# A change to a kernel

A Trainium2 kernel in Tile for eight cores. Each change is traced through the code before it is run; then its result is given, and at the end why.

## The inputs

From the reference program:

~~~python
D_MODEL = 1024
BATCH = 1
SEQ = 512
DEPTH = 2
GRID_W = 64
CTX_LEN = 256
NORM_EPS = 1e-6
MLA_HEADS = 8
MLA_Q_RANK = 256
MLA_KV_RANK = 128
MLA_NOPE = 64
MLA_ROPE = 32
MLA_V = 64
MLA_WIDTH = MLA_HEADS * MLA_V
ROPE_BASE = 10000.0
Q_BLOCK = 128
POOL_WINDOWS = (2, 4, 8, 16)
POOL_WIDTH = 512
POOL_GROUP = POOL_WIDTH // len(POOL_WINDOWS)
GLA_HEADS = 4
GLA_DK = 64
GLA_DV = 128
GLA_KW = GLA_HEADS * GLA_DK
GLA_WIDTH = GLA_HEADS * GLA_DV
GLA_GATE_RANK = 16
GLA_TAU = 16.0
GLA_CHUNK = 64
N_BRANCH = 3
IN_NAMES = ('mla_q', 'mla_kv', 'mla_kr', 'mla_gate', 'pool_x', 'pool_gate',
            'gla_q', 'gla_k', 'gla_v', 'gla_af', 'gla_ab', 'gla_gate', 'merge')
IN_SIZES = (MLA_Q_RANK, MLA_KV_RANK, MLA_ROPE, MLA_WIDTH, POOL_WIDTH, POOL_WIDTH,
            GLA_KW, GLA_KW, GLA_WIDTH, GLA_GATE_RANK, GLA_GATE_RANK, GLA_WIDTH, N_BRANCH * D_MODEL)
D_IN = sum(IN_SIZES)
kernel_name = 'hybrid_mla_pool_gla_prefix_dit'
~~~

The reference program's inputs, by name, type and shape, before any split over the cores:

~~~text
x: bfloat16 [1, 512, 1024]
c: bfloat16 [1, 1024]
ctx: bfloat16 [1, 256, 1024]
c_ctx: bfloat16 [1024]
mod_w: bfloat16 [2, 1024, 3072]
mod_b: bfloat16 [2, 3072]
pre_norm: bfloat16 [2, 1024]
post_norm: bfloat16 [2, 1024]
w_in: bfloat16 [2, 1024, 6592]
mla_q_norm: bfloat16 [2, 256]
mla_w_uq: bfloat16 [2, 256, 768]
mla_kv_norm: bfloat16 [2, 128]
mla_w_ukv: bfloat16 [2, 128, 1024]
pool_w: bfloat16 [2, 4, 128, 128]
pool_scale: bfloat16 [2, 512]
gla_af_w2: bfloat16 [2, 16, 256]
gla_af_b: bfloat16 [2, 256]
gla_ab_w2: bfloat16 [2, 16, 256]
gla_ab_b: bfloat16 [2, 256]
gla_norm: bfloat16 [2, 128]
w_branch_mla: bfloat16 [2, 512, 1024]
w_branch_pool: bfloat16 [2, 512, 1024]
w_branch_gla: bfloat16 [2, 512, 1024]
w_out: bfloat16 [2, 1024, 1024]
~~~

## The kernel

This version passes the check below. Parts that the changes do not touch are left out, as marked.

~~~python
import numpy as np
import ml_dtypes
import concourse.bass as bass
from concourse import mybir
F32 = mybir.dt.float32
BF = mybir.dt.bfloat16
AF = mybir.ActivationFunctionType
OP = mybir.AluOpType
AX = mybir.AxisListType
GROUPS = [list(range(8))]
EPS = 1e-6
WINDOWS = (2, 4, 8, 16)
SEQ_F = [("c", i) for i in range(4)] + [("x", i) for i in range(8)]
SEQ_B = [("c", 3 - i) for i in range(4)] + [("x", 7 - i) for i in range(8)]
def input_shard_spec():
    return {"mod_w": (None, None, ("core_a", "core_b", "hbm"))}
def _bf(a):
    return np.ascontiguousarray(a).astype(ml_dtypes.bfloat16)
def _tile_of(kind, chunk):
    return (chunk // 2 if kind == "x" else 4 + chunk // 2), chunk % 2
def _constants():
    c = {}
    c["ident"] = _bf(np.eye(128))
    t = np.arange(128)[:, None]
    i = np.arange(128)[None, :]
    same = (t // 64 == i // 64).astype(np.float64)
    tl = t % 64
    il = i % 64
    cf = same * ((tl <= il).astype(float) - (tl <= 31)) / 16.0
    cb = same * ((tl >= il).astype(float) - (tl >= 32)) / 16.0
    c["cum"] = _bf(np.stack([cf, cb], 1))
    mf = same * (tl <= il)
    mb = same * (tl >= il)
    c["mask"] = _bf(np.stack([mf, mb], 1))
    bm = np.zeros((128, 2, 6, 12))
    for d, seq in enumerate((SEQ_F, SEQ_B)):
        for s in range(1, 12):
            for which, (kind, ch) in (("prev", seq[s - 1]), ("cur", seq[s])):
                tt, h = _tile_of(kind, ch)
                first_half = (which == "cur") if d == 0 else (which == "prev")
                lo = 64 * h + (0 if first_half else 32)
                bm[lo:lo + 32, d, tt, s] += 1.0 / 16.0
    c["bnd"] = _bf(bm)
    band = np.zeros((8, 128, 1280))
    rc = np.zeros((8, 128, 384))
    for core in range(8):
        g, e = core // 2, core % 2
        w = WINDOWS[g]
        for L, ntile, own, off, roff in ((512, 4, 256, 0, 0), (256, 2, 128, 1024, 256)):
            tok = np.arange(L)
            q = own * e + np.arange(own)
            lo = np.clip(q - w // 2, 0, L)
            hi = np.clip(q + w // 2, 0, L)
            cnt = hi - lo
            m = ((tok[:, None] >= lo) & (tok[:, None] < hi)).astype(float)
            m -= cnt * (tok[:, None] == q)
            m = m.reshape(ntile, 128, own).transpose(1, 0, 2).reshape(128, ntile * own)
            band[core, :, off:off + ntile * own] = m
            rc[core, :, roff:roff + own] = 1.0 / cnt
    c["band"] = _bf(band)
# ... lines 61 to 68 left out
    for half in range(2):
        sl = slice(256 * half, 256 * half + 256)
        cst[half, 0:64, 0:256] = np.tile(cos[sl].T, (2, 1))
        cst[half, 64:128, 0:256] = np.tile(sin[sl].T, (2, 1))
# ... lines 73 to 75 left out
    sgn = np.tile(np.concatenate([-np.ones(8), np.ones(8)]), 2)
    c["csM"] = np.stack([cos, sin * sgn], 1).reshape(512, 64).astype(np.float32)
    return c
def kernel(tc, ins, outs):
    nc = tc.nc
    pid = nc.partition_id()
    e = pid % 2
    g = pid // 2
    out = outs[0]
    K = {n: nc.inline_tensor(v, name="cst_" + n) for n, v in _constants().items()}
    V, S, P = nc.vector, nc.scalar, nc.gpsimd
    chain = {}
    class _T:
        transpose = nc.tensor.transpose
        @staticmethod
        def matmul(o, **kw):
            ins_ = nc.tensor.matmul(o, **kw)
            prev = chain.get(o.name)
            if prev is not None:
                tc.add_manual_dep(ins_.ins, prev.ins.name, mybir.DependencyInfo(mybir.DependencyClass.NoSync, mybir.DependencyReason.DATA), reason="bank order")
            chain[o.name] = ins_
            return ins_
    T = _T
    NOSYNC = mybir.DependencyInfo(mybir.DependencyClass.NoSync, mybir.DependencyReason.DATA)
    SYNC = mybir.DependencyInfo(mybir.DependencyClass.Sync, mybir.DependencyReason.DATA)
    def act(o, i, f, **kw):
        return S.activation(o, i, f, **kw)
    nmark = [0]
    def mark(src):
        nmark[0] += 1
        m = cp.tile([1, 2], src.dtype, name=f"mk{nmark[0]}")
        return P.tensor_copy(m[:], src)
    def behind(ins_, other, how=None):
        tc.add_manual_dep(ins_.ins, other.ins.name, NOSYNC if how is None else how, reason="issue order")
        return ins_
    def load(q, after=None, **kw):
        d = q.dma_start(**kw)
        if after is not None:
            tc.add_manual_dep(d.ins, after.ins.name, SYNC, reason="dma pacing")
        return d
    def xchg(dst, src, stream, **pat):
        with tc.collective(replica_groups=GROUPS, shared_outs=[dst], sems=1, stream=stream) as cc:
            (recv,) = cc.sems
            inc = cc.remote_dma_broadcast_einops(dst, src, remote_sem=recv, **pat)
            cc.wait_inc(recv, inc, acquire=[dst])
    import contextlib
    with contextlib.ExitStack() as es:
        cp = es.enter_context(tc.sbuf_pool(name="cp", bufs=1))
        wp = es.enter_context(tc.sbuf_pool(name="wp", bufs=1))
        w2 = es.enter_context(tc.sbuf_pool(name="w2", bufs=1))
        w3 = es.enter_context(tc.sbuf_pool(name="w3", bufs=2))
        pp = es.enter_context(tc.psum_pool(name="pp", bufs=8))
        def ps():
            return pp.tile([128, 512], F32, name="ps", tag="ps")
        def psb():
            return pp.tile([128, 1024], BF, name="psb", tag="ps")
        stA = cp.tile([16, 128], BF, name="stA")
        stC = cp.tile([20, 128], BF, name="stC")
        stB = cp.tile([22, 128], BF, name="stB")
        ident = cp.tile([128, 128], BF, name="ident")
        xb = w2.tile([96, 1024], BF, name="xb", tag="xhi")
        modw = [None, None]
        modw[0] = wp.tile([128, 8, 384], BF, name="modw", tag="wg")
# ... lines 139 to 141 left out
        nc.sync.dma_start(out=stA[8:16], in_=ins["c_ctx"].rearrange("(k f) -> k f", f=128))
        nc.scalar.dma_start(out=xb[0:64], in_=ins["x"][0, bass.ds(pid * 64, 64), :])
        nc.scalar.dma_start(out=xb[64:96], in_=ins["ctx"][0, bass.ds(pid * 32, 32), :])
        nc.scalar.dma_start(out=stB[16:22], in_=ins["mod_b"].rearrange("l (j f) -> l j f", f=128)[:, bass.ds(pid * 3, 3), :])
        mw0 = ins["mod_w"][0].rearrange("(k p) c -> p k c", p=128)
        nc.sync.dma_start(out=modw[0][:, 0:4], in_=mw0[:, 0:4])
# ... lines 148 to 150 left out
        W = {}
        def weights_a(l, after, after2=None):
            d = W[l] = {}
            wv = wi[l].rearrange("(k p) c -> p k c", p=128)
            d["wv"] = wv
            d["lr"] = wp.tile([128, 8, 480], BF, name="wlr")
            load(nc.sync, after, out=d["lr"][:, 0:4, 0:416], in_=wv[:, 0:4, 0:416])
            if l == 0:
                vu_half(0, 0, None)
            load(nc.sync, after2 or after, out=d["lr"][:, :, 448:480], in_=wv[:, :, 2976:3008])
            load(nc.sync, after2 or after, out=d["lr"][:, 4:8, 0:416], in_=wv[:, 4:8, 0:416])
            P.memset(d["lr"][:, :, 416:448], 0.0)
        def weights_s(l, after):
            d = W[l]
            d["w2"] = wp.tile([97, 128], BF, name="gw2")
# ... lines 166 to 170 left out
            raw = d["raw"] = wp.tile([128, 2, 192], BF, name="uqraw")
            for kk in range(2):
                load(nc.sync, after, out=raw[:, kk], in_=ins["mla_w_uq"][l, 128 * kk:128 * kk + 128, bass.ds(g * 192, 192)])
            d["ukv"] = wp.tile([128, 2, 128], BF, name="wukv")
            for a in range(2):
                load(nc.sync, after, out=d["ukv"][:, a, :].rearrange("p (h f) -> p h f", h=2), in_=ins["mla_w_ukv"][l, :, bass.ds(g * 256, 256)].rearrange("p (h a f) -> p a h f", h=2, a=2)[:, a])
        def weights_g(l, after, js):
            d = W[l]
            if "g" not in d:
                d["g"] = wp.tile([128, 8, 3, 128], BF, name="wg", tag="wg")
            for j in js:
                load(nc.sync, after, out=d["g"][:, :, j, :], in_=d["wv"][:, :, bass.ds(g * 128 + (416, 1440, 3008)[j], 128)])
        def weights_q(l, after):
            d = W[l]
            d["qk"] = wp.tile([128, 8, 3, 64], BF, name="wqk")
            for j, base in enumerate((2208, 1952)):
                load(nc.sync, after, out=d["qk"][:, :, j, :], in_=d["wv"][:, :, bass.ds(g * 64 + base, 64)])
        def prep_uq(l, after):
            d = W[l]
            raw = d["raw"]
            d["uq"] = wp.tile([128, 2, 2, 128], BF, name="wuq")
            rv = raw[:].rearrange("p k (h f) -> p k h f", h=2)
            for kk in range(2):
                behind(P.tensor_copy(d["uq"][:, kk, 0, :].rearrange("p (h f) -> p h f", h=2), rv[:, kk, :, 0:64]), after)
                behind(P.tensor_copy(d["uq"][:, kk, 1, 0:64].rearrange("p (h f) -> p h f", h=2), rv[:, kk, :, 64:96]), after)
                vw = rv[:, kk, :, 64:96].rearrange("p h (a q f) -> p h a q f", a=2, q=2)
                vo = d["uq"][:, kk, 1, 64:128].rearrange("p (h a q f) -> p h a q f", h=2, a=2, q=2)
                behind(P.tensor_scalar(out=vo[:, :, :, 0, :], in0=vw[:, :, :, 1, :], scalar1=-1.0, scalar2=None, op0=OP.mult), after)
                behind(P.tensor_copy(out=vo[:, :, :, 1, :], in_=vw[:, :, :, 0, :]), after)
        def vu_half(l, j, after):
            d = W[l]
            if "vu" not in d:
                d["vu"] = wp.tile([128, 8, 256], BF, name="wvu")
            load(nc.sync, after, out=d["vu"][:, :, 128 * j:128 * j + 128], in_=d["wv"][:, :, bass.ds(g * 128 + (2464, 928)[j], 128)])
        def weights_v(l, after):
            d = W[l]
            wv = d["wv"]
            if l == 1:
                vu_half(l, 0, after)
                vu_half(l, 1, after)
            d["pw"] = wp.tile([128, 128], BF, name="wpool")
            load(nc.sync, after, out=d["pw"][:], in_=ins["pool_w"][l, bass.ds(g, 1), :, :].rearrange("a p f -> (a p) f"))
        def weights_m(l, after):
            d = W[l]
            d["m"] = wp.tile([128, 8, 3, 128], BF, name="wm")
            for j in range(3):
                load(nc.sync, after, out=d["m"][:, :, j, :], in_=d["wv"][:, :, bass.ds(pid * 128 + 3520 + 1024 * j, 128)])
        def weights_c(l, after):
            d = W[l]
            d["br"] = wp.tile([128, 3, 4, 128], BF, name="wbr")
            for j, nm in enumerate(("w_branch_mla", "w_branch_pool", "w_branch_gla")):
                load(nc.sync, after, out=d["br"][:, j], in_=ins[nm][l, :, bass.ds(pid * 128, 128)].rearrange("(k p) c -> p k c", p=128))
        def weights_d(l, after):
            d = W[l]
            d["o"] = wp.tile([128, 8, 1024], BF, name="wo", tag="wo")
            wov = ins["w_out"][l].rearrange("(k p) c -> p k c", p=128)
            for h in range(4):
                load(nc.sync, after, out=d["o"][:, 2 * h:2 * h + 2], in_=wov[:, 2 * h:2 * h + 2])
        ones = cp.tile([128, 128], BF, name="ones")
        P.memset(ones[:], 1.0)
        eps = cp.tile([128, 1], F32, name="eps")
        P.memset(eps[:], EPS)
        eps64 = cp.tile([128, 1], F32, name="eps64")
# ... lines 234 to 236 left out
        vecA = cp.tile([128, 16], F32, name="vecA")
        V.tensor_copy(vecA[:], pst[:, 0:16])
        th = cp.tile([128, 16], F32, name="th")
        V.tensor_scalar(out=th[:], in0=vecA[:, 0:16], scalar1=-80.0, scalar2=None, op0=OP.max)
# ... lines 241 to 243 left out
        sl2 = cp.tile([128, 16], F32, name="sl2")
        V.tensor_tensor(out=sl2[:], in0=th[:], in1=vecA[:, 0:16], op=OP.mult)
        sc = cp.tile([128, 8, 2, 2], BF, name="sc")
        sl2v = sl2[:].rearrange("p (s k) -> p k s", s=2)
        V.tensor_copy(sc[:, :, 0, :], sl2v)
        V.tensor_tensor(out=sc[:, :, 1, :], in0=sl2v, in1=sc[:, :, 0, :], op=OP.subtract)
        def row_factor(pss, o):
            act(o, pss, AF.Ln, bias=eps[:])
            act(o, o, AF.Exp, scale=-0.5)
        xT = cp.tile([128, 8, 96], BF, name="xT")
        PIECES = ((0, 4), (4, 6), (6, 8))
        sqx = [cp.tile([128, b - a, 96], BF, name=f"sqx{a}") for a, b in PIECES]
        x1 = [cp.tile([128, b - a, 96], F32, name=f"x1{a}") for a, b in PIECES]
        def flat(t):
            return t.rearrange("p k t -> p (k t)")
        def mean_sq(o, i):
            for k in range(*PIECES[i]):
                T.matmul(o, lhsT=ones[:], rhs=sqx[i][:, k - PIECES[i][0], :], start=(k == 0), stop=(k == 7))
        rsB = cp.tile([128, 96], F32, name="rsB")
# ... lines 263 to 270 left out
        vec = cp.tile([128, 22], F32, name="vec")
        V.tensor_copy(vec[:], pst2[:, 0:22])
        modA = cp.tile([128, 2, 24, 2], F32, name="modA")
        mm = [None, None]
        def mod_layer(l):
            pm = ps()
            for t in range(3):
                for k in range(8):
                    T.matmul(pm[:, 4 * t:4 * t + 4], lhsT=modw[l][:, k, 128 * t:128 * t + 128], rhs=sc[:, k].rearrange("p h s -> p (h s)"), start=(k == 0), stop=(k == 7))
            mine = cp.tile([128, 3, 2], F32, name=f"modm{l}")
            pmv = pm[:, 0:12].rearrange("p (t h s) -> p t h s", h=2, s=2)
            V.tensor_tensor(out=mine[:], in0=pmv[:, :, 0, :], in1=vec[:, 16 + 3 * l:19 + 3 * l].unsqueeze(2).to_broadcast([128, 3, 2]), op=OP.add)
            V.tensor_tensor(out=mine[:], in0=pmv[:, :, 1, :], in1=mine[:], op=OP.add)
            mm[l] = mine
            xchg(modA[:, l].rearrange("p (r t) s -> p r (t s)", t=3), mine[:].rearrange("p t s -> p (t s)"), f"mod{l}", repeat="R p f -> S p R f")
        vaug = cp.tile([128, 6, 2, 128], BF, name="vaug")
        P.memset(vaug[:], 1.0)
        def warm(n, after=None):
            pw = ps()
            for _ in range(n):
                r = T.matmul(pw[:], lhsT=ident[:], rhs=vaug[:, 0:2].rearrange("p t h f -> p (t h f)"), start=True, stop=True)
                if after is not None:
                    behind(r, after)
        mod_layer(0)
        pss0 = ps()
# ... lines 296 to 303 left out
        gain = cp.tile([96, 2, 384], BF, name="gain")
        load(nc.sync, m0, out=gain[:, :, 0:256], in_=ins["mla_q_norm"][:, :].partition_broadcast(96))
        load(nc.sync, m0, out=gain[:, :, 256:384], in_=ins["mla_kv_norm"][:, :].partition_broadcast(96))
        csM = cp.tile([64, 2, 32], F32, name="csM")
        load(nc.sync, m0, out=csM[:].rearrange("p a f -> p (a f)"), in_=K["csM"][bass.ds(pid * 64, 64), :])
        cum = cp.tile([128, 2, 128], BF, name="cum")
        bnd = cp.tile([128, 2, 6, 12], BF, name="bnd")
        msk = cp.tile([128, 2, 128], BF, name="msk")
        band = cp.tile([128, 1280], BF, name="band")
        rc = cp.tile([128, 384], F32, name="rc")
        csT = cp.tile([128, 384], F32, name="csT")
        pair = cp.tile([128, 128], F32, name="pair")
        def consts_b(after):
            load(nc.sync, after, out=csT[:], in_=K["csT"][bass.ds(e, 1), :, :].rearrange("a p f -> (a p) f"))
            load(nc.sync, after, out=cum[:], in_=K["cum"][:])
            load(nc.sync, after, out=bnd[:], in_=K["bnd"][:])
        def consts_c(after):
            load(nc.sync, after, out=band[:], in_=K["band"][bass.ds(pid, 1), :, :].rearrange("a p f -> (a p) f"))
            load(nc.sync, after, out=rc[:], in_=K["rc"][bass.ds(pid, 1), :, :].rearrange("a p f -> (a p) f"))
            load(nc.sync, after, out=pair[:], in_=K["pair"][:])
        later_memsets = []
        vecC = cp.tile([128, 20], F32, name="vecC")
        zb = cp.tile([96, 481], BF, name="zb")
        later_memsets.append((zb[:], 0.0))
        later_memsets.append((zb[:, 480:481], 1.0))
        lrT = cp.tile([128, 4, 96], BF, name="lrT")
        later_memsets.append((lrT[:], 0.0))
        every = [cp.tile([128, 8, 4, 96], BF, name=f"every{i}") for i in range(2)]
        lr = cp.tile([128, 8, 4, 96], BF, name="lr")
        qT = [cp.tile([97, 384], BF, name=f"qT{h}") for h in range(2)]
        kT = [cp.tile([97, 768], BF, name=f"kT{h}") for h in range(2)]
        for h in range(2):
            later_memsets.append((kT[h][96:97, :], 1.0))
        kte = cp.tile([128, 6, 128], BF, name="kte")
        kto = cp.tile([128, 6, 128], BF, name="kto")
        later_memsets.append((kte[:], 0.0))
        later_memsets.append((kto[:], 0.0))
        Ush = cp.tile([128, 12, 128], F32, name="Ush")
        later_memsets.append((Ush[:, 0, :], 0.0))
        mx = cp.tile([128, 2, 3, 2], F32, name="mx")
        later_memsets.append((mx[:], -3.0e38))
        ybuf = [cp.tile([128, 8, 384], BF, name=f"yb{j}") for j in range(3)]
        mT = cp.tile([128, 8, 96], BF, name="mT")
        def rstd_of(ss, o):
            act(o, ss, AF.Ln, bias=eps[0:96, :])
            act(o, o, AF.Exp, scale=-0.5)
        E40 = float(np.exp(40.0))
        SCL = 96.0 ** -0.5
        junk = w2.tile([128, 1024], BF, name="junk")
        def sigmoid(o, z, t, after=None):
            r = act(t, z, AF.Exp, scale=-1.0)
            if after is not None:
                behind(r, after)
            V.tensor_scalar(out=t, in0=t, scalar1=1.0e30, scalar2=None, op0=OP.min)
            act(t, t, AF.Ln, bias=1.0)
            act(o, t, AF.Exp, scale=-1.0)
        for l in range(2):
            w = W[l]
            last = l == 1
            nq = 256 if last else 384
            qtiles = 2 if last else 3
            nt = 64 if last else 96
            md = modA[:, l]
            scg = w2.tile([128, 8, 2], F32, name="scg")
            V.scalar_tensor_tensor(out=scg[:], in0=md[:, 8:16, :], scalar=1.0, in1=vec[:, 8 * l:8 * l + 8].unsqueeze(2).to_broadcast([128, 8, 2]), op0=OP.add, op1=OP.mult)
            hT = w2.tile([128, 8, 96], BF, name="hT")
            hm = [w2.tile([128, b - a, 96], F32, name=f"hm{a}", tag=f"hm{a}") for a, b in PIECES]
            SEG = ((0, 64), (64, 96))
            k0_ = lambda i, a: slice(a[0] - PIECES[i][0], a[1] - PIECES[i][0])
            def scale_x(E_, i, ks):
                for s, (a, b) in enumerate(SEG):
                    E_.tensor_tensor(out=hm[i][:, k0_(i, ks), a:b], in0=x1[i][:, k0_(i, ks), a:b], in1=scg[:, ks[0]:ks[1], s:s + 1].to_broadcast([128, ks[1] - ks[0], b - a]), op=OP.mult)
            def row_x(E_, i, ks):
                return E_.tensor_tensor(out=hm[i][:, k0_(i, ks), :], in0=hm[i][:, k0_(i, ks), :], in1=rsB[:].unsqueeze(1).to_broadcast([128, ks[1] - ks[0], 96]), op=OP.mult)
            def shift_x(E_, i, ks):
                r = []
                for s, (a, b) in enumerate(SEG):
                    r.append(E_.tensor_tensor(out=hT[:, ks[0]:ks[1], a:b], in0=hm[i][:, k0_(i, ks), a:b], in1=md[:, ks[0]:ks[1], s:s + 1].to_broadcast([128, ks[1] - ks[0], b - a]), op=OP.add))
                return r
            def affine(i, k):
                for s, (a, b) in enumerate(SEG):
                    act(hT[:, k, a:b], x1[i][:, k - PIECES[i][0], a:b], AF.Identity, scale=scg[:, k, s:s + 1], bias=md[:, k, s:s + 1])
            def send_h(hf, src):
                xchg(every[hf][:], hT[:, 4 * hf:4 * hf + 4, :], f"h{hf}", repeat="R p k f -> S p R k f")
                return mark(src)
            mh = []
            if l == 0:
# ... lines 391 to 399 left out
                for a in later_memsets:
                    behind(P.memset(*a), mh[1])
            else:
                row_factor(pss[:, 0:96], rsB[:])
                scale_x(V, 0, (0, 4))
# ... lines 405 to 410 left out
                mh.append(send_h(0, hT[0:1, 2, 94:96]))
                behind(row_x(V, 1, (4, 6)), ha[-1])
                row_x(V, 2, (6, 8))
                shift_x(V, 1, (4, 6))
# ... lines 415 to 419 left out
            B = {}
            vu = w2.tile([128, 6, 256], BF, name="vu")
            en = w2.tile([128, 8, 768], BF, name="en", tag="en")
            def en_copy(tp, hf):
                ks = slice(4 * hf, 4 * hf + 4)
                if tp < 2:
                    r = V.tensor_copy(en[:, ks, 256 * tp:256 * tp + 256].rearrange("p k (r f) -> p k r f", f=64), every[hf][:, 4 * tp:4 * tp + 4, :, 0:64].rearrange("p r k f -> p k r f"))
                else:
                    r = V.tensor_copy(en[:, ks, 512:768].rearrange("p k (r f) -> p k r f", f=32), every[hf][:, :, :, 64:96].rearrange("p r k f -> p k r f"))
                return r
            def vu_mm(c, i, hf):
                if hf == 0:
                    B["vu", c, i] = ps()
                pv = B["vu", c, i]
                for t in ((0, 1, 2, 3), (4, 5))[i]:
                    for k in range(4 * hf, 4 * hf + 4):
                        T.matmul(pv[:, 128 * (t % 4):128 * (t % 4) + 128], lhsT=en[:, k, 128 * t:128 * t + 128], rhs=w["vu"][:, k, 128 * c:128 * c + 128], start=(k == 0 and t == 4 * i), stop=(k == 7 and t == (3, 5)[i]))
                if hf == 1:
                    n = (4, 2)[i]
                    act(vu[:, 4 * i:4 * i + n, 128 * c:128 * c + 128], pv[:, 0:128 * n].rearrange("p (a f) -> p a f", f=128), AF.Copy)
# ... lines 440 to 445 left out
            s2 = w2.tile([96, 2], F32, name="s2")
            act(junk[0:96, 0:256], pz[0:96, 0:256], AF.Square, scale=1.0 / 16.0, accum_out=s2[:, 0:1])
            act(junk[0:96, 256:384], pz[0:96, 256:384], AF.Square, scale=128.0 ** -0.5, accum_out=s2[:, 1:2])
            r2 = w2.tile([96, 2], F32, name="r2")
            rstd_of(s2[:], r2[:])
            behind(V.tensor_copy(zb[:, 448:480], pz[0:96, 448:480]), ena)
            behind(V.tensor_copy(zb[64:96, 384:416], pz[64:96, 384:416]), ena)
            kr1 = w2.tile([64, 32], F32, name="kr1")
            kr2 = w2.tile([64, 32], F32, name="kr2")
            behind(V.tensor_tensor(out=kr1[:], in0=pz[0:64, 384:416], in1=csM[:, 0, :], op=OP.mult), ena)
            sw = pz[0:64, 384:416].rearrange("p (a q f) -> p a q f", a=2, q=2)[:, :, ::-1, :]
            V.tensor_tensor(out=kr2[:].rearrange("p (a q f) -> p a q f", a=2, q=2), in0=sw, in1=csM[:, 1, :].rearrange("p (a q f) -> p a q f", a=2, q=2), op=OP.mult)
            V.tensor_tensor(out=zb[0:64, 384:416], in0=kr1[:], in1=kr2[:], op=OP.add)
            V.scalar_tensor_tensor(out=zb[:, 0:256], in0=pz[0:96, 0:256], scalar=r2[:, 0:1], in1=gain[:, l, 0:256], op0=OP.mult, op1=OP.mult)
            V.scalar_tensor_tensor(out=zb[:, 256:384], in0=pz[0:96, 256:384], scalar=r2[:, 1:2], in1=gain[:, l, 256:384], op0=OP.mult, op1=OP.mult)
# ... lines 461 to 464 left out
            vu_mm(0, 1, 0)
            if last:
                vu_mm(1, 0, 0)
            V.tensor_copy(lrT[:, 0:3, :].rearrange("p a f -> p (a f)"), pt2[:, 0:288])
            act(lrT[0:97, 3, :], pt2[0:97, 288:384], AF.Copy)
            xchg(lr[:], lrT[:], "lr", repeat="R p k f -> S p R k f")
            ml = mark(lrT[0:1, 3, 94:96])
            if l == 0:
# ... lines 473 to 478 left out
            if l == 0:
# ... lines 480 to 486 left out
                weights_d(0, ml)
            else:
                weights_m(1, ml)
                weights_c(1, ml)
                weights_d(1, ml)
            def own_mm(o, lhs):
                for k in range(8):
                    T.matmul(o[:, 0:256], lhsT=lhs(k), rhs=every[k // 4][:, bass.ds(e * 4, 4), k % 4, 0:64], start=(k == 0), stop=(k == 7))
                if not last:
                    for k in range(8):
                        T.matmul(o[:, 256:384], lhsT=lhs(k), rhs=every[k // 4][:, bass.ds(e * 4, 4), k % 4, 64:96], start=(k == 0), stop=(k == 7))
            ln_ = w2.tile([128, 2, 768], BF, name="ln_")
            sg = w2.tile([128, 3, 384], BF, name="sg")
            la = w2.tile([128, 6, 128], BF, name="la")
            sp = w2.tile([128, 768], F32, name="sp", tag="Ep")
            q1 = w2.tile([128, 384], F32, name="q1", tag="q1")
            gsc = w2.tile([128, 12], F32, name="gsc")
            Em = w2.tile([128, 768], F32, name="Em", tag="Em")
            Ep = w2.tile([128, 768], F32, name="Ep", tag="Ep")
            ktil = w2.tile([128, 768], BF, name="ktil")
            qtil = w2.tile([128, 384], BF, name="qtil")
            kown = w2.tile([128, 384], BF, name="kown")
            So = w2.tile([128, 6, 128], BF, name="So")
            at = w2.tile([128, 3, 128], BF, name="at")
            yb = [w2.tile([128, 384], BF, name=f"yo{j}") for j in range(3)]
            lnl = w2.tile([128, 384], F32, name="lnl", tag="hm0")
            yt = w2.tile([128, 384], F32, name="yt")
            rg = w2.tile([128, 384], F32, name="rg", tag="q1")
            tm = w2.tile([128, 3, 2, 384], BF, name="tm", tag="tm")
            late = []
            rf, rb = slice(0, 64), slice(64, 128)
            def gate_mm(j):
                pg = B["pg", j] = ps()
                own_mm(pg, lambda k: w["g"][:, k, j, :])
            def gate_act(j, after=None):
                pg = B["pg", j]
                tg = w3.tile([128, 384], F32, name="tg")
                sigmoid(tg[:, 0:nq], pg[:, 0:nq], tg[:, 0:nq], after)
                late.append(V.tensor_tensor(out=sg[:, j, 0:nq], in0=pg[:, 0:nq], in1=tg[:, 0:nq], op=OP.mult))
            def gate(j):
                gate_mm(j)
                gate_act(j)
            def ln_copy():
                for j, E_ in ((1, V), (0, P)):
                    E_.tensor_copy(ln_[:, j, 0:512].rearrange("p (r f) -> p r f", f=64), lr[:, :, 2 + j, 0:64])
                    E_.tensor_copy(ln_[:, j, 512:768].rearrange("p (r f) -> p r f", f=32), lr[:, :, 2 + j, 64:96])
            def decay_logits():
                pa = B["pa"] = [ps(), ps()]
                for t in range(6):
                    T.matmul(pa[t // 4][:, 128 * (t % 4):128 * (t % 4) + 128], lhsT=ln_[64:97, 1, 128 * t:128 * t + 128], rhs=w["w2"][64:97], start=True, stop=True)
                for i, n in ((0, 512), (1, 256)):
                    sl = slice(512 * i, 512 * i + n)
                    act(sp[:, sl], pa[i][:, 0:n], AF.Abs)
                    act(sp[:, sl], sp[:, sl], AF.Exp, scale=-1.0)
                    B["spl"] = act(sp[:, sl], sp[:, sl], AF.Ln, bias=1.0)
            def decay_log():
                for i, n in ((0, 512), (1, 256)):
                    sl = slice(512 * i, 512 * i + n)
                    V.scalar_tensor_tensor(out=la[:].rearrange("p a f -> p (a f)")[:, sl], in0=B["pa"][i][:, 0:n], scalar=0.0, in1=sp[:, sl], op0=OP.min, op1=OP.subtract)
            def mla_q():
                pqr, pqn = ps(), ps()
                lqo = lambda kk, a, b: lr[:, bass.ds(e * 4, 4), kk, a:b]
                for j, pq in ((1, pqr), (0, pqn)):
                    for kk in range(2):
                        T.matmul(pq[:, 0:256], lhsT=w["uq"][:, kk, j, :], rhs=lqo(kk, 0, 64), start=(kk == 0), stop=(kk == 1))
                    if not last:
                        for kk in range(2):
                            T.matmul(pq[:, 256:384], lhsT=w["uq"][:, kk, j, :], rhs=lqo(kk, 64, 96), start=(kk == 0), stop=(kk == 1))
                V.tensor_tensor(out=q1[:, 0:nq], in0=pqr[:, 0:nq], in1=csT[:, 0:nq], op=OP.mult)
                V.tensor_tensor(out=qT[0][64:96, 0:nq], in0=q1[0:32, 0:nq], in1=q1[64:96, 0:nq], op=OP.add)
                V.tensor_tensor(out=qT[1][64:96, 0:nq], in0=q1[32:64, 0:nq], in1=q1[96:128, 0:nq], op=OP.add)
                act(qT[0][0:64, 0:nq], pqn[0:64, 0:nq], AF.Copy)
                act(qT[1][0:64, 0:nq], pqn[64:128, 0:nq], AF.Copy)
            def mla_k():
                for i, (n, a, b) in ((1, (256, 64, 96)), (0, (512, 0, 64))):
                    sl = slice(512 * i, 512 * i + n)
                    nr = b - a
                    for h in range(2):
                        P.tensor_copy(kT[h][64:96, sl].rearrange("p (r f) -> p r f", f=nr), lr[0:32, :, 3, a:b])
                    pk = ps()
                    T.matmul(pk[:, 0:n], lhsT=w["ukv"][:, 0, :], rhs=lr[:, :, 2, a:b], start=True, stop=True)
                    act(kT[0][0:64, sl], pk[0:64, 0:n], AF.Copy)
                    V.tensor_copy(kT[1][0:64, sl], pk[64:128, 0:n])
            def smax(t):
                ts = slice(128 * t, 128 * t + 128)
                px = ps()
                for h in range(2):
                    T.matmul(px[:, 256 * h:256 * h + 256], lhsT=qT[h][0:96, ts], rhs=kT[h][0:96, 512:768], start=True, stop=True)
                V.reduce_max(out=mx[:, :, t, 1], in_=px[:].rearrange("p (h f) -> p h f", h=2), axis=AX.X)
                if t < 2:
                    for h in range(2):
                        px = ps()
                        T.matmul(px[:], lhsT=qT[h][0:96, ts], rhs=kT[h][0:96, 0:512], start=True, stop=True)
                        V.reduce_max(out=mx[:, h, t, 0:1], in_=px[:], axis=AX.X)
            def neg_max():
                mb = w2.tile([128, 2, 3], BF, name="mb")
                V.tensor_tensor(out=mb[:, :, 0:qtiles], in0=mx[:, :, 0:qtiles, 0], in1=mx[:, :, 0:qtiles, 1], op=OP.max)
                for h in range(2):
                    pr = ps()
                    for t in range(qtiles):
                        T.matmul(pr[0:1, 128 * t:128 * t + 128], lhsT=mb[:, h, t:t + 1], rhs=ident[:], start=True, stop=True)
                    act(qT[h][96:97, 0:nq], pr[0:1, 0:nq], AF.Copy, scale=-1.0)
            def cum_mm():
# ... lines 590 to 598 left out
                for i, n in ((0, 512), (1, 256)):
                    sl = slice(512 * i, 512 * i + n)
                    act(Em[:, sl], pb[i][:, 0:n], AF.Exp, scale=-1.0)
                    act(Ep[:, sl], pb[i][:, 0:n], AF.Exp)
                act(gsc[:], pgx[:, 0:12], AF.Exp)
            def dup_mm(o, cs_, j, rhs):
                for k in range(8):
                    for h in range(2):
                        T.matmul(o[64 * h:64 * h + 64, cs_], lhsT=w["qk"][:, k, j, :], rhs=rhs(k), start=(k == 0), stop=(k == 7))
            def k_mm():
                pk2 = B["pk2"] = [ps(), ps()]
                dup_mm(pk2[0], slice(0, 512), 0, lambda k: every[k // 4][:, :, k % 4, 0:64])
                dup_mm(pk2[1], slice(0, 256), 0, lambda k: every[k // 4][:, :, k % 4, 64:96])
            def k_til():
                for i, n in ((0, 512), (1, 256)):
                    sl = slice(512 * i, 512 * i + n)
                    V.scalar_tensor_tensor(out=ktil[:, sl], in0=Em[:, sl], scalar=E40, in1=B["pk2"][i][:, 0:n], op0=OP.min, op1=OP.mult)
            def q_mm():
                pq2 = B["pq2"] = ps()
                own_mm(pq2, lambda k: w["qk"][:, k, 1:3, :].rearrange("p a f -> p (a f)"))
            def q_til():
                pq2 = B["pq2"]
                V.scalar_tensor_tensor(out=qtil[:, 0:256], in0=Ep[:, bass.ds(e * 256, 256)], scalar=E40, in1=pq2[:, 0:256], op0=OP.min, op1=OP.mult)
                if not last:
                    V.scalar_tensor_tensor(out=qtil[:, 256:384], in0=Ep[:, bass.ds(e * 128 + 512, 128)], scalar=E40, in1=pq2[:, 256:384], op0=OP.min, op1=OP.mult)
                P.tensor_copy(kown[:, 0:256], ktil[:, bass.ds(e * 256, 256)])
                if not last:
                    P.tensor_copy(kown[:, 256:384], ktil[:, bass.ds(e * 128 + 512, 128)])
            def k_tok():
                ptk = psb()
                for t in range(6):
                    T.transpose(ptk[:, 128 * t:128 * t + 128], ktil[:, 128 * t:128 * t + 128], ident[:])
                act(kte[0:64].rearrange("p a f -> p (a f)"), ptk[0:64, 0:768], AF.Copy)
                V.tensor_copy(kto[64:128].rearrange("p a f -> p (a f)"), ptk[64:128, 0:768])
            def states():
                pK = [ps(), ps(), ps()]
                for s in range(11):
                    for d, seq in enumerate((SEQ_F, SEQ_B)):
                        t, h = _tile_of(*seq[s])
                        kk = kte if h == 0 else kto
                        T.matmul(pK[s // 4][64 * d:64 * d + 64, 128 * (s % 4):128 * (s % 4) + 128], lhsT=kk[:, t, 64 * d:64 * d + 64], rhs=vu[:, t, 0:128], start=True, stop=True)
                V.tensor_copy(Ush[:, 1, :], pK[0][:, 0:128])
                for s in range(1, 11):
                    V.scalar_tensor_tensor(out=Ush[:, s + 1, :], in0=Ush[:, s, :], scalar=gsc[:, s:s + 1], in1=pK[s // 4][:, 128 * (s % 4):128 * (s % 4) + 128], op0=OP.mult, op1=OP.add)
            def own_states():
                gb = lambda r, ap, n: gsc[r, ap].unsqueeze(2).to_broadcast([64, n, 128])
                P.tensor_tensor(out=So[rb, 3:1:-1, :], in0=Ush[rb, bass.ds(8 - e * 4, 2), :], in1=gb(rb, bass.ds(8 - e * 4, 2), 2), op=OP.mult)
                V.tensor_tensor(out=So[rb, 1::-1, :], in0=Ush[rb, bass.ds(10 - e * 4, 2), :], in1=gb(rb, bass.ds(10 - e * 4, 2), 2), op=OP.mult)
                if not last:
                    V.tensor_tensor(out=So[rf, 4:6, :], in0=Ush[rf, bass.ds(e * 2, 2), :], in1=gb(rf, bass.ds(e * 2, 2), 2), op=OP.mult)
                    V.tensor_tensor(out=So[rb, 5:3:-1, :], in0=Ush[rb, bass.ds(2 - e * 2, 2), :], in1=gb(rb, bass.ds(2 - e * 2, 2), 2), op=OP.mult)
                V.tensor_tensor(out=So[rf, 0:4, :], in0=Ush[rf, bass.ds(e * 4 + 4, 4), :], in1=gb(rf, bass.ds(e * 4 + 4, 4), 4), op=OP.mult)
            def values():
                for tp in range(2):
                    pv = ps()
                    for u in range(3):
                        t = 3 * tp + u
                        T.matmul(pv[:, 128 * u:128 * u + 128], lhsT=ln_[:, 0, 128 * t:128 * t + 128], rhs=w["ukv"][:, 1, :], start=True, stop=True)
                    pvv = pv[:, 0:384].rearrange("p (u h f) -> p u h f", u=3, h=2)
                    act(vaug[:, 3 * tp:3 * tp + 3, 0, 0:64], pvv[:, :, 0, :], AF.Copy)
                    act(vaug[:, 3 * tp:3 * tp + 3, 1, 64:128], pvv[:, :, 1, :], AF.Copy)
            def probs(h):
                PT = B["PT", h] = w3.tile([128, 6, 384], BF, name="PT")
                for t in range(4, 6):
                    px = ps()
                    T.matmul(px[:, 0:nq], lhsT=kT[h][0:97, 128 * t:128 * t + 128], rhs=qT[h][0:97, 0:nq], start=True, stop=True)
                    act(PT[:, t, 0:nq], px[:, 0:nq], AF.Exp, scale=SCL)
                for tp in range(2):
                    px = ps()
                    for u in range(2):
                        t = 2 * tp + u
                        T.matmul(px[:, 256 * u:256 * u + 256], lhsT=kT[h][0:97, 128 * t:128 * t + 128], rhs=qT[h][0:97, 0:256], start=True, stop=True)
                    act(PT[:, 2 * tp:2 * tp + 2, 0:256], px[:].rearrange("p (u f) -> p u f", u=2), AF.Exp, scale=SCL)
            def attend(h):
                PT = B["PT", h]
                p_ = ps()
                for j, t in enumerate((4, 5, 0, 1, 2, 3)):
                    n = nq if t >= 4 else 256
                    T.matmul(p_[:, 0:n], lhsT=vaug[:, t, h, :], rhs=PT[:, t, 0:n], start=(j == 0), stop=(j == 5))
                r, lo = slice(64 * h, 64 * h + 64), slice(64 - 64 * h, 128 - 64 * h)
                act(lnl[r, 0:nq], p_[lo, 0:nq], AF.Ln)
                V.tensor_tensor(out=yt[r, 0:nq], in0=p_[r, 0:nq], in1=sg[r, 0, 0:nq], op=OP.mult)
                act(lnl[r, 0:nq], lnl[r, 0:nq], AF.Exp, scale=-1.0)
                P.tensor_tensor(out=yb[0][r, 0:nq], in0=yt[r, 0:nq], in1=lnl[r, 0:nq], op=OP.mult)
            def send(j):
                xchg(ybuf[j][:, :, 0:nq], yb[j][:, 0:nq], f"y{j}", repeat="R p f -> S p R f")
            def intra():
                pF, pB = ps(), ps()
                for t in range(qtiles):
                    ts = slice(128 * t, 128 * t + 128)
                    T.matmul(pF[:, ts], lhsT=kown[rf, ts], rhs=qtil[rf, ts], start=True, stop=True)
                    T.matmul(pB[:, ts], lhsT=kown[rb, ts], rhs=qtil[rb, ts], start=True, stop=True)
                af_ = w2.tile([128, 3, 128], BF, name="af_")
                ab_ = w2.tile([128, 3, 128], BF, name="ab_")
                V.tensor_tensor(out=af_[:, 0:qtiles], in0=pF[:, 0:nq].rearrange("p (t f) -> p t f", f=128), in1=msk[:, 0:1, :].to_broadcast([128, qtiles, 128]), op=OP.mult)
                V.tensor_tensor(out=ab_[:, 0:qtiles], in0=pB[:, 0:nq].rearrange("p (t f) -> p t f", f=128), in1=msk[:, 1:2, :].to_broadcast([128, qtiles, 128]), op=OP.mult)
                V.tensor_tensor(out=at[:, 0:qtiles], in0=af_[:, 0:qtiles], in1=ab_[:, 0:qtiles], op=OP.add)
            def gla_out():
                pO = B["pO"] = ps()
                vow = lambda t: vu[:, (bass.ds(e * 2 + t, 1) if t < 2 else bass.ds(e + 4, 1)), 0:128].rearrange("p a f -> p (a f)")
                for t in range(qtiles):
                    for h in range(2):
                        cs_ = slice(128 * t + 64 * h, 128 * t + 64 * h + 64)
                        T.matmul(pO[:, cs_], lhsT=vow(t), rhs=at[:, t, 64 * h:64 * h + 64], start=True, stop=False)
                        T.matmul(pO[:, cs_], lhsT=So[:, 2 * t + h, :], rhs=qtil[:, cs_], start=False, stop=True)
                sq = B["sq"] = w2.tile([128, 384], BF, name="sq")
                act(sq[:, 0:nq], pO[:, 0:nq], AF.Square)
                V.scalar_tensor_tensor(out=yt[:, 0:nq], in0=pO[:, 0:nq], scalar=vecC[:, 18 + l:19 + l], in1=sg[:, 2, 0:nq], op0=OP.mult, op1=OP.mult)
            def gla_norm():
                pss = ps()
                T.matmul(pss[:, 0:nq], lhsT=ones[:], rhs=B["sq"][:, 0:nq], start=True, stop=True)
                act(rg[:, 0:nq], pss[:, 0:nq], AF.Ln, scale=1.0 / 128.0, bias=eps64[:])
                act(rg[:, 0:nq], rg[:, 0:nq], AF.Exp, scale=-0.5)
                V.tensor_tensor(out=yb[2][:, 0:nq], in0=yt[:, 0:nq], in1=rg[:, 0:nq], op=OP.mult)
            def pool_a():
                ppl = ps()
                for t in range(4):
                    T.matmul(ppl[:, 0:256], lhsT=vu[:, t, 128:256], rhs=band[:, 256 * t:256 * t + 256], start=(t == 0), stop=(t == 3))
                if not last:
                    for t in range(2):
                        T.matmul(ppl[:, 256:384], lhsT=vu[:, 4 + t, 128:256], rhs=band[:, 1024 + 128 * t:1152 + 128 * t], start=(t == 0), stop=(t == 1))
                pooled = B["pooled"] = w2.tile([128, 384], BF, name="pooled")
                V.tensor_tensor(out=pooled[:, 0:nq], in0=ppl[:, 0:nq], in1=rc[:, 0:nq], op=OP.mult)
            def pool_b():
                pmx = ps()
                T.matmul(pmx[:, 0:nq], lhsT=w["pw"][:], rhs=B["pooled"][:, 0:nq], start=True, stop=True)
                V.scalar_tensor_tensor(out=yb[1][:, 0:nq], in0=pmx[:, 0:nq], scalar=vecC[:, 16 + l:17 + l], in1=sg[:, 1, 0:nq], op0=OP.mult, op1=OP.mult)
            def merge_mm(j, hf):
                pg = B["pm", j, hf] = ps()
                for k in range(8):
                    T.matmul(pg[:, 0:256], lhsT=w["m"][:, k, j, :], rhs=every[k // 4][:, 4 * hf:4 * hf + 4, k % 4, 0:64], start=(k == 0), stop=(k == 7))
                if not last:
                    for k in range(8):
                        T.matmul(pg[:, 256:384], lhsT=w["m"][:, k, j, :], rhs=every[k // 4][:, 4 * hf:4 * hf + 4, k % 4, 64:96], start=(k == 0), stop=(k == 7))
            def merge_act(j, hf):
                tg = w3.tile([128, 384], F32, name="tg")
                sigmoid(tm[:, j, hf, 0:nq], B["pm", j, hf][:, 0:nq], tg[:, 0:nq])
            def merge_gate(j, hf):
                merge_mm(j, hf)
                merge_act(j, hf)
            def load_vecC():
                pst3 = psb()
                T.transpose(pst3[:, 0:20], stC[:], ident[0:20, 0:20])
                V.tensor_copy(vecC[:], pst3[:, 0:20])
            gl = w2.tile([128, 8, 128], BF, name="gl")
            gp = w2.tile([128, 8, 2], F32, name="gp")
            def resid_a():
                gpi = V.scalar_tensor_tensor(out=gp[:], in0=md[:, 16:24, :], scalar=1.0, in1=vecC[:, 8 * l:8 * l + 8].unsqueeze(2).to_broadcast([128, 8, 2]), op0=OP.mult, op1=OP.mult)
                tc.add_manual_dep(gpi.ins, late[1].ins.name, SYNC, reason="off the startup path")
                if last:
                    P.tensor_copy(gl[:, :, 0:64], gp[:, :, 0:1].to_broadcast([128, 8, 64]))
                    for i, (a, b) in enumerate(PIECES):
                        behind(P.tensor_copy(xhl[:, 0, a:b], x1[i][:, :, 0:64]), late[1], SYNC)
                        behind(P.tensor_tensor(out=xhl[:, 1, a:b], in0=x1[i][:, :, 0:64], in1=xhl[:, 0, a:b], op=OP.subtract), late[1], SYNC)
            def resid_b():
                pg, px = ps(), ps()
                for k in range(8):
                    r = slice(64 * (k // 4), 64 * (k // 4) + 64)
                    cs_ = slice(128 * (k % 4), 128 * (k % 4) + 128)
                    T.matmul(pg[r, cs_], lhsT=gl[:, k, 0:64], rhs=ident[:], start=True, stop=True)
                    for p_ in range(2):
                        T.matmul(px[r, cs_], lhsT=xhl[:, p_, k, :], rhs=ident[:], start=(p_ == 0), stop=(p_ == 1))
                act(G[:], pg[:], AF.Copy)
                act(xu[:], px[:], AF.Copy)
            mt = [w2.tile([128, 2, 384], BF, name=f"mt{j}") for j in range(3)]
            msrc = w2.tile([128, 8, 96], BF, name="msrc")
            def branch(j, hf):
                pb_ = ps()
                for g_ in range(4):
                    T.matmul(pb_[:, 0:nq], lhsT=w["br"][:, j, g_, :], rhs=ybuf[j][:, 2 * g_ + hf, 0:nq], start=(g_ == 0), stop=(g_ == 3))
                V.tensor_tensor(out=mt[j][:, hf, 0:nq], in0=pb_[:, 0:nq], in1=tm[:, j, hf, 0:nq], op=OP.mult)
            def merge_last(a, b, hf):
                V.tensor_tensor(out=msrc[:, 4 * hf:4 * hf + 4, 0:64], in0=mt[a][:, hf, 0:256].rearrange("p (r f) -> p r f", f=64), in1=mt[b][:, hf, 0:256].rearrange("p (r f) -> p r f", f=64), op=OP.add)
                if not last:
                    V.tensor_tensor(out=msrc[:, 4 * hf:4 * hf + 4, 64:96], in0=mt[a][:, hf, 256:384].rearrange("p (r f) -> p r f", f=32), in1=mt[b][:, hf, 256:384].rearrange("p (r f) -> p r f", f=32), op=OP.add)
            if last:
                G = w2.tile([128, 512], F32, name="G")
                xu = cp.tile([128, 512], F32, name="xu")
                xhl = w2.tile([128, 2, 8, 64], BF, name="xhl")
            for tp in range(3):
                en_copy(tp, 1)
            vu_mm(0, 0, 1)
            vu_mm(0, 1, 1)
            if last:
                vu_mm(1, 0, 1)
            if not last:
                for hf in range(2):
                    vu_mm(1, 0, hf)
                    vu_mm(1, 1, hf)
            ln_copy()
            if last:
                gate_mm(0)
            decay_logits()
            mla_q()
            mla_k()
            decay_log()
            if not last:
                gate_mm(0)
            gate_act(0, B["spl"])
            behind(P.tensor_copy(w["qk"][:, :, 2, :], w["qk"][:, :, 1, :]), ml)
            k_mm()
            cum_mm()
            smax(0)
            q_mm()
            k_til()
            smax(1)
            k_tok()
            if not last:
                smax(2)
            values()
            gate_mm(1)
            gate_mm(2)
            pool_a()
            if last:
                merge_mm(0, 0)
            q_til()
            neg_max()
            if not last:
                load_vecC()
            probs(0)
            gate_act(1)
            states()
            probs(1)
            attend(0)
            gate_act(2)
            intra()
            attend(1)
            send(0)
            own_states()
            pool_b()
            send(1)
            resid_a()
            if last:
                merge_act(0, 0)
            else:
                merge_gate(0, 0)
            merge_gate(0, 1)
            if last:
                merge_gate(1, 0)
                merge_mm(1, 1)
            gla_out()
            if not last:
                merge_gate(1, 0)
            gla_norm()
            send(2)
            if last:
                merge_act(1, 1)
            if l == 0:
                my = mark(yb[2][0:1, 382:384])
                modw[1] = wp.tile([128, 8, 384], BF, name="modw", tag="wg")
                load(nc.sync, my, out=modw[1][:], in_=ins["mod_w"][1].rearrange("(k p) c -> p k c", p=128))
                weights_a(1, my)
                weights_s(1, my)
            if not last:
                merge_gate(1, 1)
            merge_gate(2, 0)
            merge_gate(2, 1)
            if last:
                resid_b()
            for hf in range(2):
                branch(0, hf)
            for hf in range(2):
                branch(1, hf)
                V.tensor_tensor(out=mt[0][:, hf, 0:nq], in0=mt[0][:, hf, 0:nq], in1=mt[1][:, hf, 0:nq], op=OP.add)
            for hf in range(2):
                branch(2, hf)
                merge_last(0, 2, hf)
            warm(7)
            xchg(mT[:, :, 0:nt], msrc[:, :, 0:nt], "m", rearrange="R p S f -> S p R f")
            if l == 0:
                mod_layer(1)
                mm_ = mark(msrc[0:1, 7, 0:2])
                weights_v(1, mm_)
                weights_g(1, mm_, (0,))
                weights_q(1, mm_)
                weights_g(1, mm_, (1, 2))
            if not last:
                po = [ps(), ps()]
                t1 = [w2.tile([128, b - a, 96], F32, name=f"t1{a}", tag=f"hm{a}") for a, b in PIECES]
                roB = w2.tile([128, 96], F32, name="roB")
                pso = ps()
                for i in range(2):
                    for f in range(4):
                        for k in range(8):
                            T.matmul(po[i][:, 96 * f:96 * f + 96], lhsT=w["o"][:, k, 512 * i + 128 * f:512 * i + 128 * f + 128], rhs=mT[:, k, :], start=(k == 0), stop=(k == 7))
                sqo = [w2.tile([128, 4, 96], BF, name=f"sqo{i}") for i in range(2)]
                for i in range(2):
                    act(flat(sqo[i][:]), po[i][:, 0:384], AF.Square, scale=1.0 / 32.0)
                    for k in range(4):
                        T.matmul(pso[:, 0:96], lhsT=ones[:], rhs=sqo[i][:, k, :], start=(i == 0 and k == 0), stop=(i == 1 and k == 3))
                    for pi, (a_, b_) in enumerate(PIECES):
                        if a_ // 4 == i:
                            src = po[i][:, 96 * (a_ % 4):96 * (a_ % 4) + 96 * (b_ - a_)].rearrange("p (k t) -> p k t", t=96)
                            for s, (a, b) in enumerate(SEG):
                                V.tensor_tensor(out=t1[pi][:, :, a:b], in0=src[:, :, a:b], in1=gp[:, a_:b_, s:s + 1].to_broadcast([128, b_ - a_, b - a]), op=OP.mult)
                row_factor(pso[:, 0:96], roB[:])
                pss = ps()
                prev = None
                for i in (0, 2, 1):
                    a, b = PIECES[i]
                    E_ = (V, V, P)[i]
                    r = E_.tensor_tensor(out=t1[i][:], in0=t1[i][:], in1=roB[:].unsqueeze(1).to_broadcast([128, b - a, 96]), op=OP.mult)
                    if i == 1:
                        behind(r, prev)
                    r = E_.tensor_tensor(out=x1[i][:], in0=t1[i][:], in1=xT[:, a:b, :], op=OP.add)
                    if i == 0:
                        prev = r
                for i in (0, 2, 1):
                    act(flat(sqx[i][:]), flat(x1[i][:]), AF.Square, scale=1.0 / 32.0)
                for i in range(3):
                    mean_sq(pss[:, 0:96], i)
                warm(5, chain[pss.name])
            else:
                pw_ = ps()
                for k in range(8):
                    for n in range(2):
                        nc.tensor.matmul(pw_[64 * n:64 * n + 64, :], lhsT=mT[:, k, 0:64], rhs=w["o"][:, k, 512 * n:512 * n + 512], start=(k == 0), stop=(k == 7))
                sf = w2.tile([128, 1], F32, name="sf")
                act(junk[:, 0:512], pw_[:], AF.Square, scale=1.0 / 32.0, accum_out=sf[:])
                tmp = w2.tile([128, 512], F32, name="tmpf", tag="tm")
                V.tensor_tensor(out=tmp[:], in0=pw_[:], in1=G[:], op=OP.mult)
                pp_ = ps()
                T.matmul(pp_[:, 0:1], lhsT=pair[:], rhs=sf[:], start=True, stop=True)
                ro = w2.tile([128, 1], F32, name="rof")
                act(ro[:], pp_[:, 0:1], AF.Ln, bias=eps[:])
                act(ro[:], ro[:], AF.Exp, scale=-0.5)
                xo = [cp.tile([128, 256], BF, name=f"xo{c}") for c in range(2)]
                for c in range(2):
                    ns = slice(256 * c, 256 * c + 256)
                    V.scalar_tensor_tensor(out=xo[c][:], in0=tmp[:, ns], scalar=ro[:], in1=xu[:, ns], op0=OP.mult, op1=OP.add)
        for c in range(2):
            fin = w2.tile([128, 8, 256], BF, name="fin", tag=("en" if c == 0 else "Em"))
            xchg(fin[:], xo[c][:], f"fin{c}", repeat="R p f -> S p R f")
            for n in range(2):
                nc.sync.dma_start(out=out[0, :, 512 * n + 256 * c:512 * n + 256 * c + 256].rearrange("(r p) f -> p r f", p=64), in_=fin[64 * n:64 * n + 64])
~~~

## The check

Each version is built for the chip and then run in the instruction-level simulator with its race detector on. The run must end, and the outputs must be finite and agree with the reference within bounds. A version can fail by a data race, a semaphore race, a deadlock, NaN or inf, wrong values, a read of memory that it has not written, or a refusal by the build. The simulator fills memory that was never written with NaN and refuses most reads of bytes that still belong to an earlier tile. Tile gives a tile its slot at its first write; tiles of one tag take their slots in the order in which the code first writes them, while other ready work may be reordered; a deadlock over slots is found when the kernel is built. The race detector takes semaphore waits and drains, with what follows from them, as order. Queue order serves between TensorE's matmuls and transposes, except in the row-tile case below; on another engine it does not order a compute instruction's write after an earlier compute instruction's read, whatever the distance. It also counts as data races, when nothing orders them, two engines on one PSUM bank and 32-partition quadrant, reads included; two matmuls from different row tiles of one tiling mode into one bank and quadrant; and two Pool instructions in which different Q7 cores both read or both write the same 16 partitions, the cores being counted from each operand's start partition. A wait on an engine's compute instruction covers its earlier compute instructions. Most reads of SBUF or PSUM bytes last written under another tensor's name are refused, padding included.

## Change 1, to the kernel above

~~~diff
--- before.py
+++ after.py
@@ -2,6 +2,7 @@
 import ml_dtypes
 import concourse.bass as bass
 from concourse import mybir
+from concourse.libnrt import PhysicalAddress, get_dma_mask_from_physical, logical_to_physical_core_id
 F32 = mybir.dt.float32
 BF = mybir.dt.bfloat16
 AF = mybir.ActivationFunctionType
@@ -922,12 +923,19 @@
                 ro = w2.tile([128, 1], F32, name="rof")
                 act(ro[:], pp_[:, 0:1], AF.Ln, bias=eps[:])
                 act(ro[:], ro[:], AF.Exp, scale=-0.5)
-                xo = [cp.tile([128, 256], BF, name=f"xo{c}") for c in range(2)]
-                for c in range(2):
-                    ns = slice(256 * c, 256 * c + 256)
-                    V.scalar_tensor_tensor(out=xo[c][:], in0=tmp[:, ns], scalar=ro[:], in1=xu[:, ns], op0=OP.mult, op1=OP.add)
-        for c in range(2):
-            fin = w2.tile([128, 8, 256], BF, name="fin", tag=("en" if c == 0 else "Em"))
-            xchg(fin[:], xo[c][:], f"fin{c}", repeat="R p f -> S p R f")
+                xo = cp.tile([128, 512], BF, name="xo")
+                V.scalar_tensor_tensor(out=xo[:], in0=tmp[:], scalar=ro[:], in1=xu[:], op0=OP.mult, op1=OP.add)
+        fin = w2.tile([128, 8, 512], BF, name="fin", tag="en")
+        with tc.collective(replica_groups=GROUPS, shared_outs=[fin[:]], sems=1, stream="fin") as cc:
+            (recv,) = cc.sems
+            for arm in tc.SwitchCoreId([mybir.EngineType.Pool], n=128):
+                rank = arm.logical % 8
+                first = arm.logical - rank
+                phys = [logical_to_physical_core_id(first + r, arm.node_id_4) for r in range(8)]
+                dst = PhysicalAddress.from_phys(phys[0], node_id=arm.node_id_4)
+                cc.remote_dma(fin[:, rank, :], xo[:], remote_sem=recv, pid=dst.pnc, routing_id=dst.rid, dma_engine_mask=get_dma_mask_from_physical(arm.pa.phys, phys[0]))
+                if rank == 0:
+                    cc.wait_inc(recv, sum(bin(get_dma_mask_from_physical(p, phys[0])).count("1") for p in phys), acquire=[fin[:]])
+        for h in range(2):
             for n in range(2):
-                nc.sync.dma_start(out=out[0, :, 512 * n + 256 * c:512 * n + 256 * c + 256].rearrange("(r p) f -> p r f", p=64), in_=fin[64 * n:64 * n + 64])
+                nc.sync.dma_start(out=out[0, 256 * h:256 * h + 256, 512 * n:512 * n + 512].rearrange("(r p) f -> p r f", p=64), in_=fin[64 * n:64 * n + 64, 4 * h:4 * h + 4])
~~~

### Trace

1. Hunks, in order.
- Import hunk: adds `PhysicalAddress`, `get_dma_mask_from_physical` and `logical_to_physical_core_id`. No buffer is touched.
- `xo` hunk: two `[128, 256]` BF tiles in `cp` become one `[128, 512]` BF tile, and two `scalar_tensor_tensor` calls become one over 512 columns of `tmp` and `xu`.
- `fin` hunk: two `[128, 8, 256]` tiles (tags "en" and "Em") become one `[128, 8, 512]` under tag "en". Two `xchg` broadcasts (streams fin0, fin1, one `recv` each) become one collective, stream "fin", one semaphore, with a `SwitchCoreId` on Pool that issues one `remote_dma` per core.
- Output hunk: four DMAs remain, now indexed by token half `h` and column half `n`.

2. Is space enough? `xo` takes 512 × 2 = 1024 B per partition, against 2 × 512 B before. `fin` takes 8 × 512 × 2 = 8192 B. Its tag "en" already holds `en = w2.tile([128, 8, 768], BF, ...)`, which is 12288 B, and a tag's slot is the maximum of its tiles. Nothing grows. Tag "Em" loses a 4096 B user but keeps the `Em` tile of 3072 B, so its slot shrinks.

3. Is the wide `scalar_tensor_tensor` legal and correct? `tmp` is `[128, 512]` F32 in SBUF, `xu` is `[128, 512]` F32 in SBUF and `ro` is `[128, 1]` F32. All start at partition 0, so two SBUF inputs from different quadrants do not occur. Each element sees the same `tmp * ro + xu`. `tmp` is written whole by `V.tensor_tensor(out=tmp[:], in0=pw_[:], in1=G[:], ...)`, and `xu` whole by `act(xu[:], px[:], AF.Copy)` in `resid_b`. The output `xo[:]` is written whole before the remote DMA reads it. This place is sound.

4. Does Python reach the new block with `xo` defined? `xo` is assigned in the `else` arm of `if not last:` when `l == 1`, and the new block stands after the loop over `l`, inside the `ExitStack`. It runs once, with both names bound.

5. Are the output indices right? `xo` partition 64n+p holds token p of this core's 64 tokens and columns 512n onward, as `nc.tensor.matmul(pw_[64 * n:64 * n + 64, :], ...)` shows. `fin[:, rank, :]` receives that from core `rank`.
- First trip, h=0, n=0: `fin[0:64, 0:4]` goes to tokens 0..255, columns 0..511, with row r*64+p from `"(r p) f -> p r f"`.
- Middle trip, h=0, n=1: `fin[64:128, 0:4]` goes to tokens 0..255, columns 512..1023.
- Last trip, h=1, n=1: `fin[64:128, 4:8]` goes to tokens 256..511, columns 512..1023.
Source shape is [64, 4, 512] on both sides. Core r holds tokens 64r.. by `ins["x"][0, bass.ds(pid * 64, 64), :]`. The layout holds wherever `fin` is filled.

6. Where does each remote DMA go? In an arm, `rank = arm.logical % 8`, `first = arm.logical - rank` and `dst = PhysicalAddress.from_phys(phys[0], ...)`.
- Logical 0: rank 0, first 0, destination `phys[0]`, the core itself, slot `fin[:, 0, :]`.
- Logical 3: rank 3, first 0, destination still `phys[0]`, slot `fin[:, 3, :]`.
- Logical 7: rank 7, destination still `phys[0]`, slot `fin[:, 7, :]`.
Every write lands in rank 0's SBUF. No arm has a destination other than `phys[0]`. The removed `xchg` used `remote_dma_broadcast_einops` with `"R p f -> S p R f"`, which filled `fin` on every one of the eight cores.

7. Does rank 0's wait count match? It sums the set bits of `get_dma_mask_from_physical(p, phys[0])` over the eight senders, and each sender passes that same mask for its own `arm.pa.phys`. If the remote DMA increments by one per engine of its mask, the sum equals what arrives. The increment rule of `remote_dma` with a mask is not printed, and the Trainium skill does not say. The two expressions are at least the same function over the same arguments, so no mismatch is visible.

8. Which waits left with the removed block? Each `xchg` had `cc.wait_inc(recv, inc, acquire=[dst])` on all cores. Now the wait sits under `if rank == 0:`, so cores 1 to 7 execute no wait. That is consistent with no increments arriving there, so those cores do not hang on `recv`. Whether the builder accepts a wait in only one arm is not shown.

9. Could a remote write reach rank 0 while rank 0 still reads `en`? The collective names `shared_outs=[fin[:]]`, as `xchg` named `dst`, and every core is in `GROUPS`. The last readers of `en` in layer 1 are the `vu_mm` matmuls, before `send(0)` and long before the "m" exchange. Rank r's `xo` depends on `mT`, which needs every core's `msrc`, including rank 0's. That `msrc` needs rank 0's `mt`, which needs branches on `ybuf`, and the sends of `yb[1]` and `yb[2]` on every core follow from `vu`. So the `en` reads on rank 0 precede those writes by data dependence.

10. Who reads `fin` on cores 1 to 7? The lines `nc.sync.dma_start(out=out[0, ...], in_=fin[64 * n:64 * n + 64, 4 * h:4 * h + 4])` stand outside the `SwitchCoreId` and outside any condition on `pid`. All eight cores execute the four DMAs. On core 3, for example, `fin`'s bytes are 8192 B of the tag "en" slot. No local instruction writes `fin`, and by step 6 no remote DMA arrives there.

11. What do those bytes hold on core 3? The slot's earlier tile is `en`, last written in layer 1 by `en_copy(tp, hf)` for tp 0..2 and both halves, which covers all 8 × 768 columns. The first 8192 B of the slot therefore still belong to `en`. The DMA reads them under `fin`, a refused read of bytes last written under another tensor's name.

12. Could something else meet first? Were stale bytes tolerated, outputs of cores 1 to 7 would be wrong values, but the read comes earlier. The removed second buffer under "Em" leaves no pending reader. `dma_start` on SP is plain, with no cast (BF to `out`, as before).

13. Weighing: the read of unfilled `fin` on seven cores does not depend on timing and follows from printed lines, if the run simulates those cores' DMAs. Less certain are a builder objection to the one-armed wait and a counting difference in `recv`. The forecast is a refused read of another tile's data by the output DMA on a core other than rank 0.

Verdict before the run: it reads memory that it has not written, or goes out of bounds (chance of passing: 21 in 100).

### Result

The version read memory that it had not written, or went out of bounds.

~~~text
concourse.bass_interp.WorkerFailure: Worker process crashed during simulation: 2 (exit code 1), 3 (exit code 1), 4 (exit code 1), 5 (exit code 1), 6 (exit code 1), 7 (exit code 1), 8 (exit code 1)
Worker 2 raised RuntimeError: Attempt to read data for sbuf tensor fin_2120 (id: 211) accessed memory that's potentially conflicting with
- en_1379 (line 423, id: 152)
(The other workers' errors are in this exception's `raised`, and on stderr.)
~~~

## Trying a fix

Steps 10 and 11 found this fault. In the message, `fin_2120` (id 211) is the new `fin`, and `en_1379` (id 152) is the slot's earlier tile; worker 1 is absent from the crashed workers 2 to 8. The output DMAs must be confined to rank 0.

~~~diff
--- before.py
+++ after.py
@@ -937,5 +937,6 @@
                 if rank == 0:
                     cc.wait_inc(recv, sum(bin(get_dma_mask_from_physical(p, phys[0])).count("1") for p in phys), acquire=[fin[:]])
-        for h in range(2):
-            for n in range(2):
-                nc.sync.dma_start(out=out[0, 256 * h:256 * h + 256, 512 * n:512 * n + 512].rearrange("(r p) f -> p r f", p=64), in_=fin[64 * n:64 * n + 64, 4 * h:4 * h + 4])
+        with tc.If(pid < 1):
+            for h in range(2):
+                for n in range(2):
+                    nc.sync.dma_start(out=out[0, 256 * h:256 * h + 256, 512 * n:512 * n + 512].rearrange("(r p) f -> p r f", p=64), in_=fin[64 * n:64 * n + 64, 4 * h:4 * h + 4])
~~~

Only the core with `pid` 0 then reads `fin`, the one core that every `remote_dma` fills, and its reads still wait for `recv` through `acquire`. No tile or count changes. The main risk is that the check also looks at `out` on cores 1 to 7, which now stays unwritten. A smaller one is a build objection to the condition on `pid`. A pass is somewhat likelier than not. Chance of passing: 62 in 100.

The patched version passed the check.

The run confirms that the guarded reads of `fin` on rank 0 pass, and that the check accepts cores 1 to 7 storing nothing; the patched version was not run on a chip. It cures the fault: those cores no longer read `fin`, and the gather stays. It gives up their copies of `out`. "The output DMAs must be confined to rank 0" is too strong: sends that fill `fin` on every core would also do.

## Why change 1 failed

The deciding rule is the checker's: most reads of SBUF or PSUM bytes last written under another tensor's name are refused, this DMA's read of `fin` among them. Before the change the `xchg` broadcast, with `repeat="R p f -> S p R f"`, wrote the whole buffer on every core, so the unconditional output DMAs had defined bytes everywhere.

On a chip the failing version would store stale `en` bytes from seven cores; whether those copies of `out` are used, the printed code does not show; not run.

The trace in hindsight. The forecast was right. Steps 10 and 11 decided it, on the single destination found in step 6; the sizes 8192 and 12288 B and the seven cores recount correctly. Step 8 is false in "cores 1 to 7 execute no wait": `cc.wait_inc` only declares a count, and the output DMAs after the join wait for the largest count over the arms, with the join padding the other cores up to it. Its doubt whether a wait may stand in one arm is settled, since the patched version keeps that arm and passes. Step 7's unseen increment rule is closed for the simulator in the same way.

To carry over. When a broadcast is replaced by sends to one core, list every core that still reads the destination buffer after the switch, and check that something writes those bytes under that name there; otherwise keep that core from reading them.
